# A change to a kernel

A Trainium2 kernel in Tile. Each change is traced through the code before it is run; then its result is given, and at the end why.

## The inputs

From the reference program:

~~~python
D_MODEL = 1024
BATCH = 1
SEQ = 128
DEPTH = 2
DEC_BATCH = 1
DEC_SEQ = 512
PAST_LEN = 128
GRID_W = 64
N_HEADS = 8
KV_HEADS = 2
HEAD_DIM = 64
Q_GROUP = N_HEADS // KV_HEADS
ATTN_WIDTH = N_HEADS * HEAD_DIM
KV_WIDTH = KV_HEADS * HEAD_DIM
WINDOW = 128
BLOCK = 128
AXIS_ROT = HEAD_DIM // 2
ROPE_BASE = 10000.0
LRU_WIDTH = 512
LRU_BLOCKS = 8
LRU_BW = LRU_WIDTH // LRU_BLOCKS
LRU_C = 8.0
CONV_W = 4
CONV_LEFT = 2
FOURIER_WIDTH = 512
FOURIER_GROUPS = 4
FOURIER_GW = FOURIER_WIDTH // FOURIER_GROUPS
D_FF = 2816
N_BRANCH = 3
N_SUB = 3
EPS = 1e-6
NEG = -1e30
IN_WIDTH = ATTN_WIDTH + 2 * KV_WIDTH + 2 * LRU_WIDTH + FOURIER_WIDTH
SPLITS = [ATTN_WIDTH,
          ATTN_WIDTH + KV_WIDTH,
          ATTN_WIDTH + 2 * KV_WIDTH,
          ATTN_WIDTH + 2 * KV_WIDTH + LRU_WIDTH,
          ATTN_WIDTH + 2 * KV_WIDTH + 2 * LRU_WIDTH]
kernel_name = "hybrid_diffusion_prefix_step"
f32 = jnp.float32
~~~

The reference program's inputs, by name, type and shape:

~~~text
x_prompt: float32 [1, 128, 1024]
x_sample: float32 [1, 512, 1024]
c: float32 [1, 1024]
cache_k: float32 [1, 2, 128, 2, 64]
cache_v: float32 [1, 2, 128, 2, 64]
state_lru: float32 [1, 2, 2, 512]
c_ctx: float32 [1024]
w_ada: float32 [2, 1024, 9216]
b_ada: float32 [2, 9216]
norm_w: float32 [2, 3, 1024]
final_norm_w: float32 [1024]
ffn1_wg: float32 [2, 1024, 2816]
ffn1_wu: float32 [2, 1024, 2816]
ffn1_wd: float32 [2, 2816, 1024]
ffn2_wg: float32 [2, 1024, 2816]
ffn2_wu: float32 [2, 1024, 2816]
ffn2_wd: float32 [2, 2816, 1024]
w_in: float32 [2, 1024, 2304]
w_branch_gate: float32 [2, 1024, 3072]
b_branch_gate: float32 [2, 3072]
attn_sink: float32 [2, 8]
w_attn_out: float32 [2, 512, 1024]
conv_w: float32 [2, 4, 512]
conv_b: float32 [2, 512]
lru_wa: float32 [2, 2, 8, 64, 64]
lru_ba: float32 [2, 2, 512]
lru_wi: float32 [2, 2, 8, 64, 64]
lru_bi: float32 [2, 2, 512]
lru_lambda: float32 [2, 2, 512]
w_lru_out: float32 [2, 512, 1024]
w_fourier_out: float32 [2, 512, 1024]
w_o: float32 [2, 1024, 1024]
~~~

## The kernel

This version passes the check below. Parts that the changes do not touch are left out, as marked.

~~~python
from collections import deque
from itertools import chain
import numpy as np
import concourse.bacc as bacc
import concourse.bass as bass
import concourse.tile as tile
from concourse import mybir
from concourse.bass_utils import run_bass_kernel_spmd
F32 = mybir.dt.float32
F32R = mybir.dt.float32r
BF = mybir.dt.bfloat16
AF = mybir.ActivationFunctionType
OP = mybir.AluOpType
AX = mybir.AxisListType
D, DEPTH, SEQ, LS, T, HT = 1024, 2, 128, 512, 640, 320
NK = 8
THIRDS = [(0, 6), (6, 8), (14, 8)]
EPS = 1e-6
XW, CW = 648, 644
PIECES = {0: [(0, 128, 0), (128, 320, 1)], 1: [(320, 640, 1)]}
SEGS = ((0, 0, 128), (131, 128, 512))
_SM = {}
def _sm_layout():
    n = 0
    for name, w in (("bada", DEPTH * 72), ("nw", DEPTH * 24), ("fnw", 8), ("gb", DEPTH * 24), ("cw", DEPTH * 16),
                    ("cb", DEPTH * 4), ("ba", DEPTH * 8), ("bi", DEPTH * 8), ("lam", DEPTH * 8), ("st", DEPTH * 8),
                    ("cT", 16), ("sink", DEPTH * 8)):
        _SM[name] = n
        n += w
    return n
NSM = _sm_layout()
ON_PE = ("PP", "PP", "PV", "PV", "PV", "PV", "PV", "PV")
CVD = 2
WARM = (20, 13, 1, 1, 8)
ON_POOL = (0, 4)
PUMPS = (2, 5)
AHEAD = 4
FILL = 32
NGATE = 2
NTMP = 4
LRU_AT = {"a": {0: 0, 4: 1}, "f": {2: 2, 5: 3}, "r": {}}
WA = [f"WA{i}" for i in range(8)]
MM = 0.147
PROD = 12 * MM
COST = {512: 0.65, 640: 0.78, 1024: 1.22, "sums": 1.3}
def classical(l, s):
    return 6 if (l, s) == (0, 0) else 4
def _plan():
    out = []
    c = lambda *key, w=1024: out.append(("c", key, w))
    for l in range(DEPTH):
        for s in (0, 2):
            if s == 2:
# ... lines 54 to 74 left out
                for d in range(8):
                    c(l, "wo", d)
            for f0, nf in THIRDS:
                n = classical(l, s) if f0 == 0 else 0
                for f in range(f0, f0 + n):
                    c(l, s, "g", f)
                    c(l, s, "u", f)
                for f in range(f0 + n, f0 + nf, 2):
                    out.append(("s", (l, s, "g", f), 1024))
                    out.append(("s", (l, s, "u", f), 1024))
                for d in range(8):
                    c(l, s, "d", f0, d, w=nf * 128)
    return out
PLAN = _plan()
second = lambda key: key[:3] + (key[3] + 1,)
LOADS = [x for kind, key, w in PLAN for x in ([(key, w)] if kind == "c" else [(key, w), (second(key), w)])]
STORED = [k for k, _ in LOADS if k[1] != "ft"]
WROW = {k: i for i, k in enumerate(STORED)}
NPE_ADA = 16
class Core:
    def __init__(self, tc, pools, io):
        self.tc, self.nc, self.io = tc, tc.nc, io
        self.sb, self.ps, self.dr = pools
# ... lines 98 to 108 left out
        self.paced, self.gen, self.t4, self.bg2 = False, None, None, deque()
        self.bg, self.credit = deque(), 0.0
    def t(self, tag, shape, dt=F32, name="t"):
        self.uid += 1
        return self.sb.tile(shape, dt, name=f"{name}_{self.uid}", tag=tag)
    def tmp2(self, dt=F32):
        self.ntmp += 1
        self.odd = None
        return self.t(f"tmp{self.ntmp % NTMP}", [128, 2 * HT], dt, "tmp")
    def tmp(self, w=HT):
        if self.odd is not None:
            t, self.odd = self.odd, None
            return t[:, HT:HT + w]
        t = self.tmp2()
        self.odd = t
        return t[:, :w]
    def pair(self, d):
        t = self.t(f"X{d // 2}", [128, 2, T], F32, "x")
        return [t[:, 0, :], t[:, 1, :]]
    def pump(self, n=99, loads=99):
        nc = self.nc
        while self.n_dma < len(LOADS) and loads:
            if len(self.raw_free) <= (max(0, self.ada_max - len(self.ada_ready)) if self.ada else 0):
                break
            loads -= 1
            key, w = LOADS[self.n_dma]
            tag = self.raw_free.pop(0)
            r = self.t(tag, [128, 1032], F32, "raw")
            self.raw[key] = (r, tag)
            src = self.io["ft"] if key[1] == "ft" else self.io["w"][WROW[key], :, :w]
            nc.sync.dma_start(r[:, :w], src)
            self.n_dma += 1
        self.steps(n)
    def steps(self, n):
        while n > 0 and self.n_split < len(PLAN):
            kind, key, w = PLAN[self.n_split]
            if not (self.one(key, w) if kind == "c" else self.operand(key)):
                return
            self.n_done += 1
            n -= 1
    def arena_for(self, key, name):
        a = self.place(key)
        if a is None:
            return None
        self.free_arenas.remove(a)
        self.arena[name] = a
        return self.t(a, [128, 2, 1032], F32R, "w")
    def one(self, key, w):
        nc = self.nc
        if key not in self.raw:
# ... lines 159 to 165 left out
        def low():
            nc.vector.tensor_tensor(t[:, 1, :w], r[:, :w], t[:, 0, :w].bitcast(F32), op=OP.subtract)
            self.w[key] = t
            self.raw_free.append(tag)
            self.pump(0)
# ... lines 171 to 177 left out
    def operand(self, key):
        nc = self.nc
        k2 = second(key)
        if self.later is not None or key not in self.raw or self.step and k2 not in self.raw:
# ... lines 182 to 184 left out
        L, R = slice(0, 512), slice(512, 1024)
        tt = nc.vector.tensor_tensor
        def split(name, src, w=1024, tag=None):
            if name == "e":
                a = next((a for a in ("WE0", "WE1") if a not in self.arena.values()), None)
                if a is None:
                    return False
                self.arena[key, name] = a
                t = self.t(a, [128, 2, 512], F32R, "w")
            else:
                t = self.arena_for(key, (key, name))
                if t is None:
                    return False
            nc.scalar.activation(t[:, 0, :w], src, AF.Copy)
            def low():
                tt(t[:, 1, :w], src, t[:, 0, :w].bitcast(F32), op=OP.subtract)
                self.w[key, name] = t
                if tag:
                    self.raw_free.append(tag)
            self.bg.append((COST[w], low))
            return True
# ... lines 206 to 224 left out
        else:
            if not split("c", r1[:, :1024], tag=tag1):
                return False
            del self.raw[key], self.raw[k2]
            self.n_split += 1
            self.step = -1
        self.step += 1
        self.pump(0)
        return True
    def place(self, key):
        l, s = key[0], key[1]
# ... lines 236 to 244 left out
        if s == "q":
            free.sort(key=lambda a: a not in WA[4:7])
        elif s == 2:
            free.sort(key=lambda a: a in WA[:4])
        return free[0] if free else None
    def get(self, key):
        while key not in self.w:
            if self.bg and (key in self.arena or self.operand_blocked()):
                self.work()
                continue
            if self.later and key in self.arena:
                self.later.popleft()()
                continue
            n = self.n_done
            self.pump(1)
            assert self.n_done > n, (key, self.free_arenas, self.arena)
        return self.w[key]
    def work(self):
        c, f = self.bg.popleft()
        self.credit -= c
        f()
    def slot(self, cost, time=PROD, ada=0, early=0):
        self.paced = True
        self.credit = min(self.credit + time - cost, time)
        for _ in range(len(self.bg)):
            if self.credit < self.bg[0][0] / 2:
                break
            self.work()
        def mod(n):
            while n > 0 and self.credit > 0 and self.ada_ready:
                self.ada_step(1)
                self.credit -= 2 * COST[1024]
                n -= 1
        mod(early)
        while self.gen and self.credit > 0:
            if not next(self.gen):
                self.gen = None
            self.credit -= 1.35
        while len(self.bg) < 3:
            n = self.n_done
            s = self.n_split < len(PLAN) and PLAN[self.n_split][0] == "s" and self.step in (2, 3)
            if s and self.credit < COST["sums"] / 2:
                break
            self.pump(1)
            if self.n_done == n:
                break
            if s:
                self.credit -= COST["sums"]
        while self.t4 and self.credit > 0.4:
            if next(self.t4, None) is None:
                self.t4 = None
            self.credit -= 0.9
        while self.bg2 and self.credit > self.bg2[0][0] / 2:
            self.work2()
        mod(ada)
        self.paced = False
    def work2(self):
        c, f = self.bg2.popleft()
        self.credit -= c
        f()
    def flush(self):
        while self.gen and next(self.gen):
            pass
        self.gen = None
    def operand_blocked(self):
        if self.n_split == len(PLAN) or PLAN[self.n_split][0] == "c":
            return False
        key = PLAN[self.n_split][1]
        return self.step in (2, 3) and (key, "  ea"[self.step]) not in self.w
    def clear(self):
        while self.bg:
            self.work()
        while self.bg2:
            self.work2()
    def done(self, key):
        del self.w[key]
        a = self.arena.pop(key)
        if not a.startswith("WE"):
            self.free_arenas.append(a)
    def mm3(self, out, wt, c0, x, first, last):
        mm = self.nc.tensor.matmul
        wh, wl = wt[:, 0, c0:c0 + 128], wt[:, 1, c0:c0 + 128]
        mm(out, wh, x[0], start=first, stop=False)
        mm(out, wh, x[1], start=False, stop=False)
        mm(out, wl, x[0], start=False, stop=last)
    def banks(self, n):
        out = [self.ring[(self.nring + i) % len(self.ring)] for i in range(n)]
        self.nring = (self.nring + n) % len(self.ring)
        return out
    def use_banks(self, ring):
        if sorted(ring) != sorted(self.ring):
            self.ring, self.nring = list(ring), 0
    def gemm(self, key, n, rhs, half, c0=0, bank=None):
        wt = self.get(key)
        o = self.bank[self.banks(1)[0] if bank is None else bank][:, :HT]
        for k in range(n):
            hi, lo = rhs(k)
            s = slice(half * HT, half * HT + HT)
            self.mm3(o, wt, c0 + k * 128, (hi[:, s], lo[:, s]), k == 0, k == n - 1)
        return o
    def strassen(self, key, base, post):
        o = [self.bank[base + n][:, :HT] for n in range(4)]
        h0, h1 = slice(0, HT), slice(HT, 2 * HT)
        hs = lambda k, s: (self.hh[k][:, s], self.hl[k][:, s])
        b11, b21 = lambda j: hs(j, h0), lambda j: hs(j + 4, h0)
        b22, t4 = lambda j: hs(j + 4, h1), lambda j: hs(j, h1)
        t = lambda n: lambda j: self.T[n, j]
        prods = (("a", 0, b11, 0), ("b", 0, t(2), 1), ("c", 0, t(3), 2), ("c", 1, t(1), 3),
                 ("a", 1, b21, 0), ("e", 0, t4, 2), ("b", 1, b22, 3))
        for n, (part, c, x, b) in enumerate(prods):
            wt = self.get((key, part))
            if part == "e" and self.t4:
                for _ in self.t4:
                    pass
                self.t4 = None
            for j in range(4):
                c0 = c * 512 + j * 128
                wh, wl = wt[:, 0, c0:c0 + 128], wt[:, 1, c0:c0 + 128]
                xh, xl = x(j)
                for i, (w, v) in enumerate(((wh, xh), (wh, xl), (wl, xh))):
                    self.nc.tensor.matmul(o[b], w, v, start=n < 4 and j + i == 0, stop=j == 3 and i == 2,
                                          skip_group_check=True)
            if n in (3, 4, 5, 6):
                self.done((key, part))
            post[n](o)
    def hr(self, k):
        return self.hh[k], self.hl[k]
    def gemm_h(self, key, half, bank=None):
        return self.gemm(key, NK, self.hr, half, bank=bank)
    def mod(self, l, i, ty, cond, d):
        return self.mods[:, l, ty, cond, i * 8 + d:i * 8 + d + 1]
    def small(self, name, c, n=1):
        b = _SM[name] + c
        return self.sm[:, b:b + n]
    def queue_ada(self, l, i, types):
        for ty in types:
            for d in range(8):
                self.ada.append((l, i, ty, d))
    def ada_load(self):
        while self.ada and self.raw_free and len(self.ada_ready) < self.ada_max:
            l, i, ty, d = self.ada.pop(0)
            tag = self.raw_free.pop(0)
            r = self.t(tag, [128, 1032], F32, "ra")[:, :D]
            self.nc.sync.dma_start(r, self.io["ada"][l * 72 + (i * 3 + ty) * 8 + d])
            self.ada_ready.append((l, i, ty, d, r, tag))
    def ada_step(self, n):
        for _ in range(n):
            self.ada_load()
            if not self.ada_ready:
                return
            l, i, ty, d, r, tag = self.ada_ready.pop(0)
            for c in range(2):
                self.nc.vector.scalar_tensor_tensor(
# ... lines 398 to 403 left out
    def ada_until(self, l, i, ty):
        while any(a[:3] == (l, i, ty) for a in self.ada) or any(a[:3] == (l, i, ty) for a in self.ada_ready):
            self.ada_step(1)
    def fin_ada(self, l, i, ty, d0, n):
        nc = self.nc
        j = (i * 3 + ty) * 8 + d0
        for c in range(2):
            m = self.mods[:, l, ty, c, i * 8 + d0:i * 8 + d0 + n]
            b = self.small("bada", l * 72 + j, n)
            nc.vector.tensor_tensor(m, m, b, op=OP.add)
            if ty == 1:
                nc.vector.scalar_tensor_tensor(m, m, 1.0, self.small("nw", l * 24 + i * 8 + d0, n),
                                               op0=OP.add, op1=OP.mult)
            elif ty == 2:
                nc.vector.tensor_scalar(m, m, 0.5, None, op0=OP.mult)
    def stats(self, d, half):
        nc = self.nc
        s = slice(half * HT, half * HT + HT)
        if d == 0:
            nc.scalar.activation(self.acc[half], self.x[d][:, s], AF.Square)
        else:
            q = self.tmp()
            nc.scalar.activation(q, self.x[d][:, s], AF.Square)
            nc.vector.tensor_tensor(self.acc[half], self.acc[half], q, op=OP.add)
    def accsplit(self, half):
        nc = self.nc
        t = self.tmp2(F32R)
        self.ahi, self.alo = t[:, :HT], t[:, HT:]
        nc.scalar.activation(self.ahi, self.acc[half], AF.Copy)
        nc.vector.tensor_tensor(self.alo, self.acc[half], self.ahi.bitcast(F32), op=OP.subtract)
    def ones_mm(self):
        mm = self.nc.tensor.matmul
        o = self.bank[self.banks(1)[0]][:, :HT]
        mm(o, self.ones, self.ahi, start=True, stop=False)
        mm(o, self.ones, self.alo, start=False, stop=True)
        return o
    def post(self, *sums):
        nc = self.nc
        ms, r0, r1, r2 = ([self.tmp() for _ in sums] for _ in range(4))
        each = [(j, half, o) for j, (half, o) in enumerate(sums)]
        for j, half, o in each:
            nc.vector.tensor_scalar(ms[j], o, 1.0 / D, EPS, op0=OP.mult, op1=OP.add)
        for j, half, o in each:
            nc.scalar.activation(r0[j], o, AF.Abs_reciprocal_sqrt, scale=1.0 / D, bias=self.eps)
        for j, half, o in each:
            nc.vector.tensor_tensor(r1[j], r0[j], r0[j], op=OP.mult)
        for j, half, o in each:
            nc.vector.scalar_tensor_tensor(r2[j], r1[j], -0.5, ms[j], op0=OP.mult, op1=OP.mult)
        for j, half, o in each:
            nc.vector.scalar_tensor_tensor(self.rstd[half], r2[j], 1.5, r0[j], op0=OP.add, op1=OP.mult)
    def hmake(self, l, i, half, ks, pumps=(), low1=None):
        nc = self.nc
        for ty in (0, 1):
            self.ada_until(l, i, ty)
        todo = [(k, h) for k in ks for h in ((half,) if half in (0, 1) else half)]
        hx = {}
        sl = lambda h: slice(h * HT, h * HT + HT)
        def pre(j):
            k, half = todo[j]
            hx[j] = self.tmp()
            nc.gpsimd.tensor_tensor(hx[j], self.x[k][:, sl(half)], self.rstd[half], op=OP.mult)
        def high(j):
            k, half = todo[j]
            h = hx[j]
            for a, b, c in PIECES[half]:
                p = h[:, a - half * HT:b - half * HT]
                if c == 0:
                    nc.scalar.activation(p, p, AF.Identity, bias=self.mod(l, i, 0, c, k), scale=self.mod(l, i, 1, c, k))
                else:
                    nc.vector.tensor_scalar(p, p, self.mod(l, i, 1, c, k), self.mod(l, i, 0, c, k),
                                            op0=OP.mult, op1=OP.add)
            nc.scalar.activation(self.hh[k][:, sl(half)], h, AF.Copy)
        def low(j):
            k, half = todo[j]
            e = low1 if low1 and half else nc.vector
            e.tensor_tensor(self.hl[k][:, sl(half)], hx[j], self.hh[k][:, sl(half)].bitcast(F32), op=OP.subtract)
        n = len(todo)
        for j in range(min(n, 3)):
            pre(j)
        for j in range(n + 1):
            if j < n:
                high(j)
                if j + 3 < n:
                    pre(j + 3)
            if j:
                low(j - 1)
                while self.later:
                    self.later.popleft()()
                if j - 1 in pumps:
                    self.later = deque()
                    self.pump(1)
        self.later = None
    def yout(self, half, ks):
        nc = self.nc
        for k in ks:
            y = self.tmp()
            s = slice(half * HT, half * HT + HT)
            nc.vector.scalar_tensor_tensor(y, self.x[k][:, s], self.small("fnw", k), self.rstd[half],
                                           op0=OP.mult, op1=OP.mult)
            nc.sync.dma_start(self.io["y"][k, :, s], y)
    def xadd(self, l, i, d, half, o):
        nc = self.nc
        for a, b, c in PIECES[half]:
            nc.vector.scalar_tensor_tensor(self.x[d][:, a:b], o[:, a - half * HT:b - half * HT],
                                           self.mod(l, i, 2, c, d), self.x[d][:, a:b], op0=OP.mult, op1=OP.add)
    def tail(self, l, i, key, n, rhs, ahead):
        nc = self.nc
        self.ada_until(l, i, 2)
        nxt = (l, i + 1) if i < 2 else (l + 1, 0)
        fin = nxt[0] == DEPTH
        if not fin:
            for ty in (0, 1):
                self.ada_until(*nxt, ty)
        def prod(d, half):
            o = self.gemm(key(d), n, rhs, half)
            if half == 1:
                self.done(key(d))
            return o
        def evac(d, half, o):
            self.xadd(l, i, d, half, o)
            self.stats(d, half)
        def unit(d, half):
            evac(d, half, prod(d, half))
        def h(half, ks):
            if fin:
                self.yout(half, ks)
            else:
                self.hmake(nxt[0], nxt[1], half, ks, PUMPS)
        nc.scalar.activation(self.warm, self.one1, AF.Abs_reciprocal_sqrt)
        for d in range(ahead):
            unit(d, 0)
            self.pump(1)
        for d in range(8 - ahead):
            unit(d, 1)
            self.pump(1)
            unit(d + ahead, 0)
        self.accsplit(0)
        last = [(8 - ahead, prod(8 - ahead, 1))]
        self.post((0, self.ones_mm()))
        for d in range(9 - ahead, 8):
            last.append((d, prod(d, 1)))
        h(0, range(8))
        if fin:
            self.finish(l, i, last)
            return
        for d, o in last:
            evac(d, 1, o)
        self.accsplit(1)
        self.pump(2)
    def finish(self, l, i, last):
        nc = self.nc
        mm = nc.tensor.matmul
        s = slice(HT, 2 * HT)
        x = [t[:, s] for t in self.x]
        qs = []
        def square(d):
            qs.append(self.tmp())
            nc.scalar.activation(qs[-1], x[d], AF.Square)
        def scale(d):
            nc.scalar.activation(x[d], x[d], AF.Copy, scale=self.small("fnw", d))
        add = lambda: nc.vector.tensor_tensor(self.acc[1], self.acc[1], qs.pop(0), op=OP.add)
        for d in range(8 - len(last)):
            scale(d)
        for n, (d, o) in enumerate(last):
            if d == 7:
                add()
            self.xadd(l, i, d, 1, o)
            if d == 7:
                self.accsplit(1)
            square(d)
            if 0 < n and d < 7:
                add()
        o = self.bank[self.banks(1)[0]][:, :HT]
        mm(o, self.ones, self.ahi, start=True, stop=False)
        mm(o, self.ones, self.alo, start=False, stop=False)
        mm(o, self.ones.bitcast(F32), qs[0], start=False, stop=True)
        self.post((1, o))
        for d in range(8 - len(last), 8):
            scale(d)
        for d in range(8):
            y = self.tmp()
            e = nc.gpsimd if d in ON_POOL else nc.vector
            e.tensor_tensor(y, x[d], self.rstd[1], op=OP.mult)
            (nc.scalar if d in ON_POOL else nc.sync).dma_start(self.io["y"][d, :, s], y)
    def group(self, keys, half):
        wts = [self.get(k) for k in keys]
        os = [self.bank[b][:, :HT] for b in self.banks(len(keys))]
        s = slice(half * HT, half * HT + HT)
        for k in range(NK):
            for wt, o in zip(wts, os):
                self.mm3(o, wt, k * 128, (self.hh[k][:, s], self.hl[k][:, s]), k == 0, k == NK - 1)
        if half == 1:
            for k in keys:
                self.done(k)
        return os
    def norm1(self, l, i):
        self.post((1, self.ones_mm()))
        self.hmake(l, i, 1, range(8))
    def second_half(self, l, i):
        nc = self.nc
# ... lines 604 to 609 left out
        def mul(k):
            nc.vector.tensor_tensor(self.xf[k], self.x[k][:, s], self.rstd[1], op=OP.mult)
            nc.scalar.activation(self.xf[k], self.xf[k], AF.Identity, bias=self.mod(l, i, 0, 1, k),
                                 scale=self.mod(l, i, 1, 1, k))
            nc.scalar.activation(self.hh[k][:, s], self.xf[k], AF.Copy)
        def low(k):
            nc.vector.tensor_tensor(self.hl[k][:, s], self.xf[k], self.hh[k][:, s].bitcast(F32), op=OP.subtract)
# ... lines 617 to 621 left out
    def whole(self):
        t = [self.t(f"RA{6 + n}", [128, 2 * XW], F32, "xf") for n in range(2)]
        self.xf = [t[k // 4][:, k % 4 * HT:k % 4 * HT + HT] for k in range(8)]
    def sums(self, again):
# ... lines 626 to 629 left out
        if again:
            self.whole()
            for k in (0, 4, 1, 5, 2, 6, 3, 7):
                tt(self.xf[k], f(self.hh[k][:, h1]), f(self.hl[k][:, h1]), op=OP.add)
                if k >= 4:
                    yield True
        assert all(a in self.free_arenas for a in WA[4:])
        tiles = []
# ... lines 638 to 640 left out
        self.T = {}
        for n, (t, j) in enumerate((t, j) for t in (2, 3, 1) for j in range(4)):
            x = tiles[n // 3][:, n % 3]
            self.T[t, j] = x[:, 0, :], x[:, 1, :]
        def split(dst, src):
            nc.scalar.activation(dst[0], src, AF.Copy)
            return lambda: tt(dst[1], src, f(dst[0]), op=OP.subtract)
        lows = []
        for j in range(4):
            x12, x22 = self.xf[j], self.xf[j + 4]
# ... lines 651 to 653 left out
            new = [split(self.T[1, j], t1)]
            yield True
            tt(x12, x22, x12, op=OP.subtract)
            new.append(split(self.T[3, j], x12))
            tt(x22, x22, t1, op=OP.subtract)
            new.append(split(self.T[2, j], x22))
            yield True
            for z in lows:
                z()
            lows = new
            yield True
        for z in lows:
            z()
        yield True
        for j in range(4):
            x22 = self.xf[j + 4]
            tt(x22, f(self.hh[j + 4][:, h0]), x22, op=OP.subtract)
            tt(x22, x22, f(self.hl[j + 4][:, h0]), op=OP.add)
            yield True
        yield False
        lows = []
        for j in range(4):
            dst = self.hh[j][:, h1], self.hl[j][:, h1]
            new = split(dst, self.xf[j + 4])
            for z in lows:
                z()
            lows = [new]
            yield True
        lows[0]()
    def ffn(self, l, i, first=None):
        nc = self.nc
        hid = {}
        def hidden(f):
            r = f - f0
            if r not in hid:
                hid[r] = self.t(f"RA{r}", [128, 2, XW], F32R, "hid")
            return hid[r]
        def evac(f, half, og, ou, pump=1):
            h = hidden(f)
            s = slice(half * HT, half * HT + HT)
            sg, hd = self.tmp(), self.tmp()
            nc.scalar.activation(sg, og, AF.Silu)
            nc.vector.tensor_tensor(hd, ou, sg, op=OP.mult)
            nc.scalar.activation(h[:, 0, s], hd, AF.Copy)
            low = lambda: nc.vector.tensor_tensor(h[:, 1, s], hd, h[:, 0, s].bitcast(F32), op=OP.subtract)
            if pump is None:
                self.bg.appendleft((0.47, low))
                return
            self.pump(pump)
            low()
        def unit(f, half, pump=1):
            og = self.gemm_h((l, i, "g", f), half)
            ou = self.gemm_h((l, i, "u", f), half)
            if half == 1:
                self.done((l, i, "g", f))
                self.done((l, i, "u", f))
            evac(f, half, og, ou, pump)
        def pair(f):
            tt = nc.vector.tensor_tensor
            lo, hi = slice(0, HT), slice(HT, 2 * HT)
            gate, up = [], []
            side = self.slot
            def finish(n):
                tt(up[n], up[n], gate[n], op=OP.mult)
                h = hidden(f + n)
                nc.scalar.activation(h[:, 0, :T], up[n], AF.Copy)
                self.bg2.append((COST[T], lambda: tt(h[:, 1, :T], up[n], h[:, 0, :T].bitcast(F32), op=OP.subtract)))
            def posts(x, isup):
                U, V = x[0][:, hi], x[1][:, hi]
                def p0(o):
                    nc.scalar.activation(U, o[0], AF.Copy)
                    side(0.0)
                def p1(o):
                    tt(U, U, o[1], op=OP.add)
                    side(0.47)
                def p2(o):
                    tt(V, U, o[2], op=OP.add)
                    side(0.47)
                def p3(o):
                    tt(V, V, o[3], op=OP.add)
                    side(0.47)
                def p4(o):
                    nc.scalar.activation(x[0][:, lo], o[0], AF.Copy if isup else AF.Silu)
                    side(0.0)
                def p5(o):
                    tt(x[1][:, lo], U, o[2], op=OP.add)
                    if isup:
                        finish(1)
                    else:
                        nc.scalar.activation(x[1], x[1], AF.Silu)
                    side(0.47 + COST[T] * isup)
                def p6(o):
                    tt(U, U, o[3], op=OP.add)
                    if isup:
                        finish(0)
                    else:
                        nc.scalar.activation(U, U, AF.Silu)
                    side(0.47 + COST[T] * isup)
# ... lines 752 to 758 left out
        for f0, nf in THIRDS:
            hid.clear()
            n = classical(l, i) if f0 == 0 else 0
            if f0 == 0:
                keys = [(l, i, a, f) for f in (0, 1) for a in "gu"]
                if first:
                    os = first(keys)
                    for f in (0, 1):
                        for half in range(2):
                            if (f, half) == (1, 1):
                                os.append(self.gemm_h(keys[3], 1))
                            evac(f, half, os[2 * f + 4 * half], os[2 * f + 4 * half + 1])
                    for k in keys:
                        self.done(k)
                    self.pump(2)
                    sums = self.sums(True)
                    for f in range(2, n):
                        if f == 3:
                            self.gen = sums
                        for half in range(2):
                            unit(f, half, None)
                            self.slot(0.5, 6 * NK * MM, 1, 1)
                else:
                    os = self.group(keys[:2], 0)
                    self.pump(1)
                    evac(0, 0, os[0], os[1], pump=0)
                    nc.scalar.activation(self.warm, self.one1, AF.Abs_reciprocal_sqrt)
                    self.second_half(l, i)
                    unit(1, 0, pump=1)
                    os = self.group(keys[:2], 1)
                    self.pump(1)
                    sums = self.gen = self.sums(False)
                    evac(0, 1, os[0], os[1], None)
                    self.slot(1.0, 6 * NK * MM)
                    unit(1, 1, None)
                    self.slot(0.5, 6 * NK * MM)
                    for f in range(2, n):
                        for half in range(2):
                            unit(f, half, None)
                            self.slot(0.5, 6 * NK * MM)
                if n < nf:
                    self.flush()
                    self.t4 = sums
            for f in range(f0 + n, f0 + nf, 2):
                pair(f)
            self.clear()
            if f0 == THIRDS[-1][0]:
                self.free_arenas += WA[4:]
            self.use_banks(range(8))
            rhs = lambda k: (hid[k][:, 0, :T], hid[k][:, 1, :T])
            key = lambda d: (l, i, "d", f0, d)
            if f0 == THIRDS[-1][0]:
                self.tail(l, i, key, nf, rhs, AHEAD)
                return
            self.ada_until(l, i, 2)
            self.ada_max = 2
            if f0 and first:
                self.bg.extend((0.2, lambda f=f: f()) for f in self.softplus())
            for d in range(8):
                for half in range(2):
                    o = self.gemm(key(d), nf, rhs, half)
                    if half == 1:
                        self.done(key(d))
                    self.xadd(l, i, d, half, o)
                    if d == 7 and half == 1:
                        self.ada_max = 1
                    self.slot(0.65 if half == 0 else 0.5, 3 * nf * MM, 1)
            if n == nf:
                self.flush()
                self.t4 = sums
    def mixer(self, l):
        nc, tc = self.nc, self.tc
        bank = self.bank
# ... lines 832 to 837 left out
        if "WA7" in self.free_arenas:
            self.free_arenas.remove("WA7")
        assert "WA7" not in self.arena.values()
        kraw = self.t("WA7", [128, 2064], F32, "kraw")
        vraw = kvr[:, :T]
        cos, sin = kvr[:, T:T + LS], rtmp[:, 1, :LS]
        keys = [(l, "q", "k"), (l, "q", 0)]
        def kevac(half, o):
            if half == 0:
                nc.scalar.activation(kraw[:, 0:320], o, AF.Copy)
            else:
                nc.scalar.activation(kraw[:, 320:384], o[:, :64], AF.Copy)
                nc.scalar.activation(kraw[:, 512:768], o[:, 64:320], AF.Copy)
        q = [None] * 4
        def take():
            a = next(a for a in WA[4:7] if a in self.free_arenas)
            self.free_arenas.remove(a)
            return a
# ... lines 856 to 860 left out
        def rope1(t):
            if t == "k":
                nc.vector.stream_shuffle(kraw[:, 896:896 + 640], kraw[:, 128:768], swap)
                nc.vector.tensor_tensor(sk, sk, seg(sin), op=OP.mult)
                nc.gpsimd.tensor_tensor(rk, rk, seg(cos), op=OP.mult)
                return
            r, s = qr[t][:, 128:640], sh[t % 2]
            nc.vector.stream_shuffle(s, r, swap)
            nc.vector.tensor_tensor(s, s, sin, op=OP.mult)
            nc.gpsimd.tensor_tensor(r, r, cos, op=OP.mult)
        def rope2(t):
            if t == "k":
                nc.vector.tensor_tensor(rk, rk, sk, op=OP.add)
                nc.scalar.activation(kt[:, 0, :768], kraw[:, :768], AF.Copy)
                return
            r = qr[t][:, 128:640]
            q[t] = self.t(f"RA{t}", [128, 2, XW], F32R, "q")
            nc.vector.tensor_tensor(r, r, sh[t % 2], op=OP.add)
            nc.scalar.activation(q[t][:, 0, :T], qr[t], AF.Copy)
        def rope3(t):
            if t == "k":
                nc.vector.tensor_tensor(kt[:, 1, :768], kraw[:, :768], kt[:, 0, :768].bitcast(F32), op=OP.subtract)
            else:
                nc.vector.tensor_tensor(q[t][:, 1, :T], qr[t], q[t][:, 0, :T].bitcast(F32), op=OP.subtract)
        for half in range(2):
# ... lines 886 to 900 left out
            for t in ("v", 1, 2, 3):
# ... lines 902 to 913 left out
                if half == 0 and t == 1:
                    self.norm1(l, 1)
                    spill = [self.dr.tile([128, T], F32, name=f"spill{l}_{d}") for d in range(8)]
# ... lines 917 to 921 left out
        V = self.t(take(), [128, 2064], F32, "vx")[:, :768].rearrange("p (a b) -> p a b", a=6)
# ... lines 923 to 952 left out
            def square():
                nonlocal a
                a = self.tmp()
                nc.scalar.activation(a, y, AF.Square, scale=0.044715 ** 0.5)
            def cubic():
                nc.vector.scalar_tensor_tensor(a, a, 1.0, y, op0=OP.add, op1=OP.mult)
# ... lines 959 to 999 left out
        def fill(n):
            for _ in range(n):
                if next(fil, self) is self:
                    return
# ... lines 1004 to 1013 left out
        slots = [w7[:, i, :1024] for i in range(2)] + [self.t(x, [128, 2 * T], F32, "pt")[:, :1024] for x in ("X0", "X1")]
        slots = [x.rearrange("p (c q) -> p c q", c=4) for x in slots]
        self.use_banks((0, 1))
        LOW, UPP = self.masks[:, 0:128], self.masks[:, 128:256]
# ... lines 1018 to 1026 left out
        def s1(pair):
            n = units[pair[0]][0]
            qc, kc, kv, masks = blocks[n]
            N = 128 * len(kv)
# ... lines 1031 to 1054 left out
            nc.scalar.activation(e, e, AF.Exp)
        def sums(pair):
            n, h = units[pair[0]]
            e, z = (sm[:, n % 2, i, h:h + 5:4] for i in (3, 2))
            nc.vector.tensor_tensor(e, e, z, op=OP.add)
            nc.vector.reciprocal(e, e)
        def norm(pair):
            for u in pair:
                n, h = units[u]
                w = pt_[:, u % 4, :128 * len(blocks[n][2])]
                nc.scalar.activation(w, w, AF.Copy, scale=sm[:, n % 2, 3, h:h + 1])
        def slot(u):
            return slots[(u // 4 * 2 + u % 2) % 4], slice(u // 2 % 2 * 128, u // 2 % 2 * 128 + 128)
        def s2(u):
            kv = blocks[units[u][0]][2]
            N = 128 * len(kv)
            o = bank[4 + u % 2]
            for c in range(len(kv)):
                nc.tensor.transpose(o[:, c * 128:c * 128 + 128], pt_[:, u % 4, c * 128:c * 128 + 128], self.ident)
            pt, cols = slot(u)
            o = o[:, :N].rearrange("p (c q) -> p c q", q=128)
            nc.scalar.activation(pt[:, :len(kv), cols], o, AF.Copy)
        def s3(u):
            n, h = units[u]
            kv = blocks[n][2]
            for c, v in enumerate(kv):
                for g in range(2):
                    mm(bank[6 + n % 2][64 * g:64 * g + 64, h * 128:h * 128 + 256], V[:, v, 64 * g:64 * g + 64],
                       slot(u + g)[0][:, c, :], start=c == 0, stop=c == len(kv) - 1)
        def s4(n):
            qc = blocks[n][0]
            o = bank[6 + n % 2]
            for t in range(4):
                nc.scalar.activation(q[t][:, 0, qc:qc + 128], o[:, t * 128:t * 128 + 128], AF.Copy)
            for t in range(4):
                nc.vector.tensor_tensor(q[t][:, 1, qc:qc + 128], o[:, t * 128:t * 128 + 128],
                                        q[t][:, 0, qc:qc + 128].bitcast(F32), op=OP.subtract)
        NU = len(units)
# ... lines 1093 to 1120 left out
        def lru(j):
            L = [self.t(f"WA{4 + a}", [128, 3, CW], F32, "lru") for a in range(2)]
            L = [x[:, b, :] for x in L for b in range(3)]
            XH = self.t("WA6", [128, 2, CW], F32R, "xh")
# ... lines 1125 to 1132 left out
            for dr in range(2):
# ... lines 1134 to 1155 left out
                for n, (pc, t0, ln) in enumerate(SEGS):
                    A, B, H = a[:, pc:pc + ln], u[:, pc:pc + ln], hd[:, pc:pc + ln]
                    if dr:
                        A, B, H = A[:, ::-1], B[:, ::-1], H[:, ::-1]
# ... lines 1160 to 1176 left out
        def merge_out(d):
            if d not in merged:
                if d < 4:
                    m = self.t(f"RA{d}", [128, 2, XW], F32R, "mg")
                    merged[d] = m[:, 0, :T], m[:, 1, :T]
                else:
                    if not spare:
                        for a in WA[4:7]:
                            m = self.t(a, [128, 3, T], F32R, "mg")
                            spare.extend(m[:, i, :] for i in range(3))
                    merged[d] = spare.pop(0), spare.pop(0)
            return merged[d]
        def step():
            while side:
                if next(side[0], self) is self:
                    side.pop(0)
                    continue
                return
        def drain():
            while side:
                step()
        def gate_pair(b, d, after=None):
            for half in range(2):
                if (d, half) in gates:
                    continue
                for _ in gate(b, d, half):
                    pass
                if after:
                    next(after, None)
                step()
        def merge(b, rhs, after=None):
# ... lines 1208 to 1259 left out
        CC, SC, CP, SP_, ALT = fc[:, 0:128], fc[:, 128:256], fc[:, 256:384], fc[:, 384:512], fc[:, 512:770]
# ... lines 1261 to 1265 left out
        def fold(g, half, o):
            X = xfr[g % 2]
            nc.scalar.activation(X[:, half_s(half)], o, AF.Copy)
            if half == 1:
                E, O = eo[g % 2][:, :256], eo[g % 2][:, 256:]
                nc.vector.tensor_copy(E[:, 0:1], X[:, 128:129])
                nc.vector.tensor_copy(O[:, 0:1], X[:, 128:129])
                rev = X[:, 385:640][:, ::-1]
                nc.vector.tensor_tensor(E[:, 1:256], X[:, 129:384], rev, op=OP.add)
                nc.vector.tensor_tensor(O[:, 1:256], X[:, 129:384], rev, op=OP.subtract)
        def four1(g):
            X = xfr[g % 2]
            E, O = eo[g % 2][:, :256], eo[g % 2][:, 256:]
# ... lines 1279 to 1290 left out
        def four2(g):
            ft = self.get((l, "ft", 0))
            Th, Tl = f5[:, g % 2, 0, :], f5[:, g % 2, 1, :]
            P, Q, R = bank[6][:, 0:258], bank[7][:, 0:258], bank[6][:, 384:512]
# ... lines 1295 to 1312 left out
        def xf(g):
            for half in range(2):
                o = self.gemm_h((l, "xf", g), half)
                fold(g, half, o)
                if half == 1:
                    self.done((l, "xf", g))
                self.pump(1)
# ... lines 1320 to 1328 left out
        def rest():
            four2(2)
            four1(3)
            yield
            four2(3)
            self.done((l, "ft", 0))
            self.free_arenas.append("WA7")
            yield
# ... lines 1337 to 1340 left out
    def start(self):
        nc, io = self.nc, self.io
        S = self.sb
        self.sm = S.tile([128, NSM], F32, name="small")
        nc.sync.dma_start(self.sm, io["small"])
        self.hh = [S.tile([128, T], F32R, name=f"hh{k}") for k in range(8)]
        self.hl = [S.tile([128, T], F32R, name=f"hl{k}") for k in range(8)]
        self.bank = [self.ps.tile([128, 512], F32, name=f"bank{i}") for i in range(8)]
        acc = S.tile([128, T], F32, name="acc")
        self.acc = [acc[:, :HT], acc[:, HT:]]
        self.rstd = [S.tile([128, HT], F32, name=f"rstd{i}") for i in range(2)]
        self.mods = S.tile([128, DEPTH, 3, 2, 24], F32, name="mods")
        self.sto = S.tile([128, DEPTH * 8], F32, name="sto")
        self.att = S.tile([128, 2, 4, 8], F32, name="att")
        self.ident = S.tile([128, 128], F32, name="ident")
        self.identb = S.tile([128, 128], BF, name="identb")
        self.masks = S.tile([128, 256], BF, name="masks")
        self.ones = S.tile([128, 128], F32R, name="ones")
        self.nsink = S.tile([128, DEPTH * 8], F32, name="nsink")
        self.hgb = S.tile([128, DEPTH * 24], F32, name="hgb")
        self.csp = S.tile([128, 3, DEPTH * 8], F32, name="csp")
        self.one1 = S.tile([128, 1], F32, name="one1")
        self.warm = S.tile([128, 1], F32, name="warm")
        nc.vector.memset(self.one1, 1.0)
        self.eps = S.tile([128, 1], F32, name='eps')
        nc.vector.memset(self.eps, EPS)
        self.wk = S.tile([128, 6, DEPTH * 8], F32, name="wk")
        sc = S.tile([128, 8, 2], F32, name="sc")
        self.junk = acc.bitcast(BF)[:, :D]
        j32 = S.tile([128, 128], F32, name="one")
        self.free_arenas = WA[:6] + WA[7:]
        bank = self.bank
# ... lines 1373 to 1375 left out
        def load(d, types=(0, 1)):
            for ty in types:
                r = self.t(f"RA{(2 * d + ty) % 8}", [128, 2 * XW], F32, "an")
                nc.sync.dma_start(r[:, :D], io["adan"][2 * d + ty] if on_pe(ty, d) else io["ada"][ty * 8 + d])
                chunks[d, ty] = r
# ... lines 1381 to 1395 left out
        load(3)
        def warm(n, alone=True):
            for _ in range(n):
                mm(bank[6][:, :256], self.masks[:, :128], self.masks, start=alone, stop=alone)
# ... lines 1400 to 1405 left out
        self.rows = S.tile([128, 2, D], F32, name="rows")
# ... lines 1407 to 1411 left out
        def ada_pe(d, types=(0, 1), w=0):
            for ty in types:
                if on_pe(ty, d):
                    o = bank[3 if d == 1 else 7][:, 4 * d + 2 * ty:4 * d + 2 * ty + 2]
                    for k in range(8):
                        mm(o, chunks[d, ty][:, k * 128:k * 128 + 128], sc[:, k, :], start=k == 0, stop=k == 7)
                        warm(w)
                        yield
# ... lines 1420 to 1432 left out
        for half in range(2):
# ... lines 1434 to 1507 left out
    def softplus(self):
        nc = self.nc
        todo = []
        class Later:
            def __init__(self, e):
                self.e = e
            def __getattr__(self, name):
                return lambda *a, **k: todo.append(lambda: getattr(self.e, name)(*a, **k))
        v, act = Later(nc.vector), Later(nc.scalar)
        wk = self.wk
        lam = self.small("lam", 0, DEPTH * 8)
        u, e, d, s, s2, p = (wk[:, i, :] for i in range(6))
        v.scalar_tensor_tensor(u, lam, -1.0, lam, op0=OP.mult, op1=OP.max)
        act.activation(e, u, AF.Tanh, scale=1.0 / 32)
        v.tensor_scalar(d, e, 1.0, None, op0=OP.add)
        v.reciprocal(d, d)
        v.tensor_scalar(e, e, -1.0, 1.0, op0=OP.mult, op1=OP.add)
        v.tensor_tensor(e, e, d, op=OP.mult)
        for _ in range(4):
            v.tensor_tensor(e, e, e, op=OP.mult)
        v.tensor_scalar(d, e, 2.0, None, op0=OP.add)
        v.reciprocal(d, d)
        v.tensor_tensor(s, e, d, op=OP.mult)
        v.tensor_tensor(s2, s, s, op=OP.mult)
        v.tensor_scalar(p, s2, 1.0 / 19, None, op0=OP.mult)
        for k in range(8, 0, -1):
            v.scalar_tensor_tensor(p, p, 1.0 / (2 * k + 1), s2, op0=OP.add, op1=OP.mult)
        v.scalar_tensor_tensor(p, p, 1.0, s, op0=OP.add, op1=OP.mult)
        v.tensor_scalar(d, lam, -1.0, 0.0, op0=OP.mult, op1=OP.max)
        v.tensor_scalar(d, d, 4.0, None, op0=OP.mult)
        v.scalar_tensor_tensor(s, p, 8.0, d, op0=OP.mult, op1=OP.add)
        for i, c in enumerate((-2.0, -4.0, 2.0)):
            v.tensor_scalar(self.csp[:, i, :], s, c, None, op0=OP.mult)
        return todo
    def run(self):
        first = self.start()
        for l in range(DEPTH):
            self.ffn(l, 0, first)
            first = None
            self.mixer(l)
            self.ffn(l, 2)
        assert not self.ada and not self.ada_ready
        self.nc.sync.dma_start(self.io["st"], self.sto)
def tables():
# ... lines 1552 to 1557 left out
    ax, j, hi = p // 32, p % 16, (p % 32) // 16
    C = cos[ax, :, j]
    S = sin[ax, :, j] * np.where(hi, 1.0, -1.0)[:, None].astype(np.float32)
# ... lines 1561 to 1570 left out
def prepare(inputs):
# ... lines 1572 to 1577 left out
    def tile_(w, m):
        c = w[:, m * 128:m * 128 + 128]
        return c.reshape(-1, 128, 128).transpose(1, 0, 2).reshape(128, -1)
    W = np.zeros((len(STORED), 128, 1024), np.float32)
# ... lines 1582 to 1594 left out
    for key, row in WROW.items():
        l = key[0]
        if key[1] in (0, 2):
# ... lines 1598 to 1612 left out
        elif key[1] in ("xr", "yr", "xf"):
# ... lines 1614 to 1630 left out
    def put(name, v):
        sm[:, _SM[name]:_SM[name] + v.shape[1]] = v
# ... lines 1633 to 1649 left out
OUTS = {"y": (8, 128, T), "nk": (DEPTH, 128, 128), "nv": (DEPTH, 128, 128), "st": (128, DEPTH * 8)}
def build(tc, **io):
    with tc.tile_pool(name="sb", bufs=1) as sb, \
            tc.tile_pool(name="ps", bufs=1, space=bass.MemoryType.PSUM) as ps, \
            tc.tile_pool(name="dr", bufs=1, space=bass.MemoryType.DRAM) as dr, tc.manual_schedule():
        Core(tc, (sb, ps, dr), io).run()
def finish(r):
    y = r["y"].reshape(D, T).T
    nk = r["nk"].reshape(DEPTH, 2, 64, SEQ).transpose(0, 3, 1, 2)[None]
    nv = r["nv"].reshape(DEPTH, 2, 64, SEQ).transpose(0, 3, 1, 2)[None]
    st = r["st"].reshape(128, DEPTH, 2, 4).transpose(1, 2, 3, 0).reshape(1, DEPTH, 2, 512)
    f = np.ascontiguousarray
    return f(y[None, :SEQ]), f(y[None, SEQ:]), f(nk), f(nv), f(st)
def kernel(**inputs):
    nc = bacc.Bacc("TRN2", target_bir_lowering=False, num_devices=1, dynamic_dma_scratch_size=1024)
    arrays = prepare(inputs)
    io = {n: nc.dram_tensor(n, a.shape, F32, kind="ExternalInput").ap() for n, a in arrays.items()}
    for n, s in OUTS.items():
        io[n] = nc.dram_tensor(n, s, F32, kind="ExternalOutput").ap()
    with tile.TileContext(nc) as tc:
        build(tc, **io)
    r = run_bass_kernel_spmd(nc, [arrays], core_ids=[0]).results[0]
    return finish(r)
~~~

## The check

Each version is built for the chip and then run in the instruction-level simulator with its race detector on. The run must end, and the outputs must be finite and agree with the reference within bounds. A version can fail by a data race, a semaphore race, a deadlock, NaN or inf, wrong values, a read of memory that it has not written, or a refusal by the build. The simulator fills memory that was never written with NaN and refuses most reads of bytes that still belong to an earlier tile. Tile gives a tile its slot at its first write; tiles of one tag take their slots in the order in which the code first writes them, while other ready work may be reordered; a deadlock over slots is found when the kernel is built.

## Change 1, to the kernel above

~~~diff
--- before.py
+++ after.py
@@ -33,7 +33,8 @@
 CVD = 2
 WARM = (20, 13, 1, 1, 8)
 ON_POOL = (0, 4)
-PUMPS = (2, 5)
+LAST_AT = 1
+PUMPS = (4, 6)
 AHEAD = 4
 FILL = 32
 NGATE = 2
@@ -276,24 +277,28 @@
                 self.credit -= 2 * COST[1024]
                 n -= 1
         mod(early)
-        while self.gen and self.credit > 0:
-            if not next(self.gen):
-                self.gen = None
-            self.credit -= 1.35
-        while len(self.bg) < 3:
-            n = self.n_done
-            s = self.n_split < len(PLAN) and PLAN[self.n_split][0] == "s" and self.step in (2, 3)
-            if s and self.credit < COST["sums"] / 2:
-                break
-            self.pump(1)
-            if self.n_done == n:
-                break
-            if s:
-                self.credit -= COST["sums"]
+        more = True
+        while more:
+            more = False
+            if self.gen and self.credit > 0:
+                more = next(self.gen)
+                if not more:
+                    self.gen = None
+                self.credit -= 1.35
+            if len(self.bg) < 3:
+                n = self.n_done
+                s = self.n_split < len(PLAN) and PLAN[self.n_split][0] == "s" and self.step in (2, 3)
+                if s and self.credit < COST["sums"] / 2:
+                    continue
+                self.pump(1)
+                if self.n_done > n:
+                    more = True
+                    if s:
+                        self.credit -= COST["sums"]
         while self.t4 and self.credit > 0.4:
             if next(self.t4, None) is None:
                 self.t4 = None
-            self.credit -= 0.9
+            self.credit -= 1.35
         while self.bg2 and self.credit > self.bg2[0][0] / 2:
             self.work2()
         mod(ada)
@@ -334,13 +339,15 @@
     def use_banks(self, ring):
         if sorted(ring) != sorted(self.ring):
             self.ring, self.nring = list(ring), 0
-    def gemm(self, key, n, rhs, half, c0=0, bank=None):
+    def gemm(self, key, n, rhs, half, c0=0, bank=None, stop=True, more=None):
         wt = self.get(key)
-        o = self.bank[self.banks(1)[0] if bank is None else bank][:, :HT]
-        for k in range(n):
+        o = more
+        if more is None:
+            o = self.bank[self.banks(1)[0] if bank is None else bank][:, :HT]
+        for k in range(n) if more is None else (n - 2, n - 1):
             hi, lo = rhs(k)
             s = slice(half * HT, half * HT + HT)
-            self.mm3(o, wt, c0 + k * 128, (hi[:, s], lo[:, s]), k == 0, k == n - 1)
+            self.mm3(o, wt, c0 + k * 128, (hi[:, s], lo[:, s]), k == 0, stop and k == n - 1)
         return o
     def strassen(self, key, base, post):
         o = [self.bank[base + n][:, :HT] for n in range(4)]
@@ -451,7 +458,7 @@
             nc.vector.scalar_tensor_tensor(r2[j], r1[j], -0.5, ms[j], op0=OP.mult, op1=OP.mult)
         for j, half, o in each:
             nc.vector.scalar_tensor_tensor(self.rstd[half], r2[j], 1.5, r0[j], op0=OP.add, op1=OP.mult)
-    def hmake(self, l, i, half, ks, pumps=(), low1=None):
+    def hmake(self, l, i, half, ks, pumps=(), low1=None, at={}):
         nc = self.nc
         for ty in (0, 1):
             self.ada_until(l, i, ty)
@@ -489,6 +496,8 @@
                 low(j - 1)
                 while self.later:
                     self.later.popleft()()
+                for f in at.get(j - 1, ()):
+                    f()
                 if j - 1 in pumps:
                     self.later = deque()
                     self.pump(1)
@@ -542,13 +551,16 @@
         self.post((0, self.ones_mm()))
         for d in range(9 - ahead, 8):
             last.append((d, prod(d, 1)))
-        h(0, range(8))
         if fin:
+            h(0, range(8))
             self.finish(l, i, last)
             return
-        for d, o in last:
-            evac(d, 1, o)
-        self.accsplit(1)
+        n = len(last)
+        at = {}
+        for j, (d, o) in enumerate(last):
+            at.setdefault(min(6, LAST_AT + 4 - n + j), []).append(lambda d=d, o=o: evac(d, 1, o))
+        at[max(at)].append(lambda: self.accsplit(1))
+        self.hmake(nxt[0], nxt[1], 0, range(8), PUMPS, at=at)
         self.pump(2)
     def finish(self, l, i, last):
         nc = self.nc
@@ -665,14 +677,12 @@
         for z in lows:
             z()
         yield True
+        yield False
+        lows = []
         for j in range(4):
             x22 = self.xf[j + 4]
             tt(x22, f(self.hh[j + 4][:, h0]), x22, op=OP.subtract)
             tt(x22, x22, f(self.hl[j + 4][:, h0]), op=OP.add)
-            yield True
-        yield False
-        lows = []
-        for j in range(4):
             dst = self.hh[j][:, h1], self.hl[j][:, h1]
             new = split(dst, self.xf[j + 4])
             for z in lows:
@@ -814,9 +824,10 @@
             self.ada_max = 2
             if f0 and first:
                 self.bg.extend((0.2, lambda f=f: f()) for f in self.softplus())
+            lead = [self.gemm(key(0), nf - 2, rhs, half, stop=False) for half in range(2)]
             for d in range(8):
                 for half in range(2):
-                    o = self.gemm(key(d), nf, rhs, half)
+                    o = self.gemm(key(d), nf, rhs, half, more=lead.pop(0) if lead else None)
                     if half == 1:
                         self.done(key(d))
                     self.xadd(l, i, d, half, o)
~~~

### Trace

1. Hunks in order.
- Constants: `LAST_AT = 1` is new and `PUMPS` goes from (2, 5) to (4, 6).
- `slot`: generator steps and pumps alternate. A `t4` step costs 1.35 credit instead of 0.9.
- `gemm`: gains `stop` and `more`, so an open PSUM group can be continued with k = n-2, n-1.
- `hmake`: gains `at`, callbacks run after `low(j - 1)`.
- `tail`: the last second-half evacuations and `accsplit(1)` move inside `hmake`. They use tags tmp0..tmp3, `x`, `acc` and PSUM banks.
- `sums`: the x22 arithmetic moves past `yield False` (`xf` in RA6/RA7, `hh`, `hl`).
- `ffn`: `lead` opens two down-projection groups before the loop.

2. `slot`. Can the loop fail to end? Each pass repeats only if the generator returned True, which costs 1.35 credit, or if `n_done` grew. Pumping stops at three `bg` entries or when `n_done` stands still. With low credit on an "s" item, `continue` goes back with `more` as the generator left it, and the next pass has less credit. The loop ends. On False, `self.gen = None` is set as before, so `flush` does not run past that point. The order of arena taking against `assert all(a in self.free_arenas for a in WA[4:])` depends on `place`, partly left out. Generator steps and pumps were already mixed across slots, and the printed lines show no failure.

3. `gemm` and `lead`. Take nf = 6. The lead issues k = 0..3 for half 0 in one ring bank and for half 1 in the next, with `start` only at k = 0. Then d = 0 pops them in order and issues k = 4, 5 with `start` false and `stop` at k = 5. For nf = 8 it is k = 0..5, then 6, 7. Could one group's start clear the other's written bits? The Trainium skill's PSUM page says a first matmul clears the bits of its own 2 KiB bank on the written quadrants; `banks(1)` advances the ring between the two, so the banks differ. `get(key(0))` holds the weights until `done(key(0))` after half 1. `self.clear()` has already issued the hidden low parts. The f0 = 14 third returns through `tail` before this code. This place is sound.

4. `sums`. x22 now gets its last two operations after `yield False`, in the `t4` phase. Does anything use `xf[j+4]` or change its sources in between? The old `t4` part also read `self.xf[j + 4]`, so RA7 was live that long already. `hh[j+4][:, h0]` and `hl[j+4][:, h0]` are only read by the products. Part "e" first drains `self.t4`, and hid r = 6, 7 come only in a later pair. For j = 0..3 the low part of j runs during j+1, and after j = 3 `lows[0]()` runs. Each x22 is computed before its split, so the values hold.

5. `tail`: which callbacks go where? In the FFN tail `ahead` = AHEAD = 4, so `last` holds d = 4, 5, 6, 7 and n = 4. The key is min(6, 1 + 4 - 4 + j) = 1, 2, 3, 4. `at[max(at)]` is at[4], so `accsplit(1)` follows the evacuation of d = 7 after `low(4)`. All four run, in order. The `acc` sum is therefore complete before the split. The `ahead` used in the mixer's tail is in left-out lines.

6. The temporaries. `tmp()` hands out halves of a tile, `tmp2()` takes a fresh tile and drops `odd`, and the tags cycle over NTMP = 4 with a pool of `bufs=1`. Number the tiles from `accsplit(0)`:
- tile 0: ahi/alo of half 0, `odd` None.
- `post` takes four halves: tile 1 (ms, r0) and tile 2 (r1, r2).
- pre(0), pre(1): tile 3. pre(2): tile 4 low half.

7. The `hmake` loop, with todo = 8 entries:
- j=0: high(0), pre(3) takes tile 4 high half.
- j=1: high(1), pre(4) takes tile 5 low half, low(0).
- j=2: high(2), pre(5) takes tile 5 high half, low(1), at[1]: stats(4) takes tile 6 low half.
- j=3: high(3), pre(6) takes tile 6 high half, low(2), at[2]: stats(5) takes tile 7 low half. Tile 7 replaces tile 3 (hx0, hx1), both finished.
- j=4: high(4), pre(7) takes tile 7 high half, low(3), at[3]: stats(6) takes tile 8 low half. It replaces tile 4 (hx2, hx3), and low(3) has just been issued.
- j=5: high(5), no pre, low(4), at[4]: stats(7) takes tile 8 high half, then `accsplit(1)` takes tile 9.

8. Is tile 5 finished when tile 9 takes its slot (9 mod 4 = 5 mod 4)? Tile 5 holds hx4 and hx5. `low(4)` is issued, but `low(5)`, which reads `hx[j]` at `e.tensor_tensor(self.hl[k][:, sl(half)], hx[j], ...)`, comes only at j = 6. The slot cannot be released before that read.

9. Follow the waits. The first write of tile 9 is ScalarE's `nc.scalar.activation(self.ahi, self.acc[half], AF.Copy)`, which needs tile 5 released, that is `low(5)` on VectorE. Ahead of `low(5)` on VectorE, in code order, stands `nc.vector.tensor_tensor(self.alo, ..., self.ahi...)`, which needs that same activation. The Trainium skill's TensorE page gives VectorE and ScalarE strict FIFO queues, so neither can step over its blocked head. ScalarE waits for `low(5)`, `low(5)` stands behind alo, and alo waits for ScalarE. Could other ready work be moved forward? `build` enters `tc.manual_schedule()`, which points to the written order being kept, so `low(5)` is not expected to be lifted out.

10. Could the parity differ, so that hx5 lies elsewhere? `accsplit(0)` resets `odd`, and `post` with one sum takes an even four halves. `prod`, `xadd` and `done` take none. Weight splits use raw and arena tags in their printed parts; `one`, `operand` and `ada_step` are partly left out. No printed line shifts the count. The old code called `accsplit(1)` after all eight lows, so this overlap is new.

11. PSUM during the new interleaving: the four held products lie in separate ring banks until their evacuation, and no new matmul group is opened inside `hmake`. The changed `PUMPS` only move pumps after low(4) and low(6). Neither adds a fault.

12. Weighing. The `lead` groups, `slot` and `sums` close. The slot cycle between tile 5's `low(5)` and tile 9's first write is met in the first FFN tail, (l, i) = (0, 0), whatever the data. It is expected as a deadlock over slots found when the kernel is built. The remaining doubt is whether the builder would reorder `low(5)`, or whether hidden temporaries shift the ring.

Verdict before the run: it deadlocks (chance of passing: 9 in 100).

### Result

The version deadlocked.

~~~text
DeadlockException: Deadlock detected!
Tile raw_333_4657 (needed by I-4658, InstDMACopy from kernel.py::140) is waiting for a slot of tag 'raw4' of pool 'sb' (bufs=1); all of that tag's slots are held by raw_312_4277.
Tile tmp_331_4647 (needed by I-4648, InstActivation from kernel.py::439) is waiting for a slot of tag 'tmp2' of pool 'sb' (bufs=1); all of that tag's slots are held by tmp_327_4610.
If the tiles on a line above must be live at the same time, raise bufs= for their tag or give some of them another tag.
  line 1680, in kernel: with tile.TileContext(nc) as tc:
~~~

## Trying a fix

Steps 8 and 9 hold: tmp_331 is tile 9, tmp_327 is tile 5, and I-4648 is the activation of `accsplit(1)` waiting for tag tmp2. raw_333, waiting for raw_312 on raw4, is likely a follower. The split must come after `low(5)`; the evacuations may stay.

~~~diff
--- before.py
+++ after.py
@@ -560,5 +560,5 @@
         for j, (d, o) in enumerate(last):
             at.setdefault(min(6, LAST_AT + 4 - n + j), []).append(lambda d=d, o=o: evac(d, 1, o))
-        at[max(at)].append(lambda: self.accsplit(1))
+        at.setdefault(max(at) + 1, []).append(lambda: self.accsplit(1))
         self.hmake(nxt[0], nxt[1], 0, range(8), PUMPS, at=at)
         self.pump(2)
~~~

The last key is 4, so the split now runs after `low(5)`, when hx4 and hx5 have had all their reads. Tile 9 can then follow tile 5, and no later `tmp` call inside `hmake` shifts the ring. The pump after `low(4)` now precedes the split, but its printed lines leave `acc` alone. The mixer's `ahead`, arena choice under the alternating `slot` and the later `sums` paths rest partly on left-out lines. Chance of passing: 77 in 100.

The patched version passed the check.

The pass confirms that the reported cycle is gone and that no second fault hid behind it in the check; the patched version was not run on a chip. The patch cures the fault for the check. It keeps all the evacuations inside `hmake` and gives up one position: the split now follows `low(5)` and the pump after `low(4)`. That pump's left-out lines, the new `PUMPS` and the `slot` change were tested only together.

## Why change 1 failed

The rule that decides the case is that a tag with one slot passes to its next tile only after the last read of the tile before, while each engine keeps the written order. The slot part comes from `NTMP = 4`, `bufs=1` and the message; that the written order is kept was read from `tc.manual_schedule()`, and the message agrees with it. Before the change `self.accsplit(1)` stood behind the whole of `hmake`, so every `low` had been written ahead of it.

On a chip. The build stops while the instructions are being ordered, so no program exists and nothing reaches a chip.

The trace in hindsight. The forecast of a deadlock was right, and steps 7 to 9 decided it. Step 10 rested on left-out lines of `one`, `operand` and `ada_step`; the message fits its count. Step 9's reading of `manual_schedule` was an inference, which the reported deadlock bears out. Step 12 placed the fault in the first FFN tail; the message does not name the tail, so that stays likely. The patched version keeps the lines that steps 2, 3, 4 and 11 examined, and it passed the check.

To carry over. When work that takes rotating temporaries is moved into a software-pipelined loop under a manual schedule, count the tiles from the last reset and check that neither the last reader of the tile being replaced, nor anything that this reader waits for, stands in its engine's order behind the new tile's first write or behind anything that waits for that write.
